# Rework of the final norm's square sum across PE, VectorE and GpSimd, with filler matmuls before it, and a reordering of weight splits and gate rows on ScalarE

A Trainium2 kernel in raw Bass, reviewed for correctness before it was run.

## The reference

~~~python
import functools
import jax, jax.numpy as jnp
from jax import lax
import numpy as np
import math
D_MODEL = 1024
BATCH = 1
SEQ = 512
DEPTH = 1
HEAD_DIM = 64
GROUP_WIDTH = D_MODEL // 4
MIX_WIDTH = 4 * GROUP_WIDTH
N_GROUP_HEADS = GROUP_WIDTH // HEAD_DIM
SHORT_CONV_K = 3
DSWA_CONFIGS = ((128, 1), (512, 4), (2048, 16))
POOL_WINDOWS = (2, 4, 8, 16)
POOL_GROUP = GROUP_WIDTH // len(POOL_WINDOWS)
ROPE_THETA = 500000.0
ROPE_DIM = HEAD_DIM // 4
Q_BLOCK = 128
MEM_LEN = 256
XA_HEADS = 4
XA_HEAD_DIM = D_MODEL // XA_HEADS
D_FF = ((8 * D_MODEL // 3 + 127) // 128) * 128
FFN_CONV_K = 3
RMS_EPS = 1e-6
NEG_INF = -1e30
FORGET_BIAS_INIT = 3.0
N_IN = 3 * GROUP_WIDTH + 3 * GROUP_WIDTH + 3 * GROUP_WIDTH + N_GROUP_HEADS + GROUP_WIDTH
def rms_norm(t, g):
    tf = t.astype(jnp.float32)
    y = tf * lax.rsqrt(jnp.mean(tf * tf, axis=-1, keepdims=True) + RMS_EPS)
    return (y * g.astype(jnp.float32)).astype(t.dtype)
def causal_depthwise_conv(t, w):
    K, C = w.shape
    return lax.conv_general_dilated(
        t, w.astype(t.dtype)[:, None, :], window_strides=(1,), padding=((K - 1, 0),),
        dimension_numbers=("NWC", "WIO", "NWC"), feature_group_count=C)
def to_heads(t):
    B, S, W = t.shape
    return t.reshape(B, S, W // HEAD_DIM, HEAD_DIM).transpose(0, 2, 1, 3)
def from_heads(t):
    B, H, S, dh = t.shape
    return t.transpose(0, 2, 1, 3).reshape(B, S, H * dh)
def rope_tables(positions):
    inv_freq = ROPE_THETA ** (-jnp.arange(0, ROPE_DIM, 2, dtype=jnp.float32) / ROPE_DIM)
    ang = positions.astype(jnp.float32)[:, None, :, None] * inv_freq
    return jnp.cos(ang), jnp.sin(ang)
def apply_partial_rope(t, cos, sin):
    tf = t.astype(jnp.float32)
    r1, r2 = jnp.split(tf[..., :ROPE_DIM], 2, axis=-1)
    rot = jnp.concatenate([r1 * cos - r2 * sin, r2 * cos + r1 * sin], axis=-1)
    return jnp.concatenate([rot, tf[..., ROPE_DIM:]], axis=-1).astype(t.dtype)
def short_conv_mixer(p, w_conv):
    h, b_gate, c_gate = jnp.split(p, 3, axis=-1)
    return b_gate * causal_depthwise_conv(c_gate * h, w_conv)
def dilated_attention(q, k, v):
    B, H, S, dh = q.shape
    nb = S // Q_BLOCK
    qb = q.reshape(B, H, nb, Q_BLOCK, dh).transpose(2, 0, 1, 3, 4)
    kf = k.astype(jnp.float32)
    vf = v.astype(jnp.float32)
    scale = dh ** -0.5
    def block(args):
        i, qi = args
        t = i * Q_BLOCK + jnp.arange(Q_BLOCK)
        qs = qi.astype(jnp.float32) * scale
        scores, values = [], []
        for window, dil in DSWA_CONFIGS:
            idx = t[:, None] - dil * jnp.arange(window // dil + 1)[None, :]
            idxc = jnp.maximum(idx, 0)
            kg = kf[:, :, idxc]
            s = jnp.einsum("bhqd,bhqnd->bhqn", qs, kg)
            scores.append(jnp.where(idx >= 0, s, NEG_INF))
            values.append(vf[:, :, idxc])
        m = functools.reduce(jnp.maximum, [s.max(axis=-1, keepdims=True) for s in scores])
        num, den = 0.0, 0.0
        for s, vg in zip(scores, values):
            e = jnp.exp(s - m)
            num = num + jnp.einsum("bhqn,bhqnd->bhqd", e, vg)
            den = den + e.sum(axis=-1, keepdims=True)
        return num / den
    o = lax.map(block, (jnp.arange(nb), qb))
    return o.transpose(1, 2, 0, 3, 4).reshape(B, H, S, dh).astype(q.dtype)
def dilated_mixer(p, cos, sin):
    q, k, v = [to_heads(t) for t in jnp.split(p, 3, axis=-1)]
    q = apply_partial_rope(q, cos, sin)
    k = apply_partial_rope(k, cos, sin)
    return from_heads(dilated_attention(q, k, v))
def forgetting_attention(q, k, v, c):
    B, H, S, dh = q.shape
    nb = S // Q_BLOCK
    qb = q.reshape(B, H, nb, Q_BLOCK, dh).transpose(2, 0, 1, 3, 4)
    cb = c.reshape(B, H, nb, Q_BLOCK).transpose(2, 0, 1, 3)
    kf = k.astype(jnp.float32)
    vf = v.astype(jnp.float32)
    kpos = jnp.arange(S)
    scale = dh ** -0.5
    def block(args):
        i, qi, ci = args
        t = i * Q_BLOCK + jnp.arange(Q_BLOCK)
        s = jnp.einsum("bhqd,bhkd->bhqk", qi.astype(jnp.float32) * scale, kf)
        s = s + ci[..., None] - c[:, :, None, :]
        s = jnp.where(kpos[None, :] <= t[:, None], s, NEG_INF)
        return jnp.einsum("bhqk,bhkd->bhqd", jax.nn.softmax(s, axis=-1), vf)
    o = lax.map(block, (jnp.arange(nb), qb, cb))
    return o.transpose(1, 2, 0, 3, 4).reshape(B, H, S, dh).astype(q.dtype)
def forgetting_mixer(p, b_f):
    G = GROUP_WIDTH
    q, k, v = to_heads(p[..., :G]), to_heads(p[..., G:2 * G]), to_heads(p[..., 2 * G:3 * G])
    logf = jax.nn.log_sigmoid(p[..., 3 * G:].astype(jnp.float32) + b_f.astype(jnp.float32))
    c = jnp.cumsum(logf, axis=1).transpose(0, 2, 1)
    return from_heads(forgetting_attention(q, k, v, c))
def pool_mixer(p, w_pool, scale):
    B, S, _ = p.shape
    pf = p.astype(jnp.float32).reshape(B, S, len(POOL_WINDOWS), POOL_GROUP)
    cs = jnp.cumsum(pf, axis=1)
    cs0 = jnp.concatenate([jnp.zeros_like(cs[:, :1]), cs], axis=1)
    t = jnp.arange(S)
    outs = []
    for g, w in enumerate(POOL_WINDOWS):
        upper = cs0[:, 1:, g]
        lower = cs0[:, jnp.maximum(t + 1 - w, 0), g]
        cnt = jnp.minimum(t + 1, w).astype(jnp.float32)[None, :, None]
        outs.append((upper - lower) / cnt - pf[:, :, g])
    z = jnp.stack(outs, axis=2)
    y = jnp.einsum("bsgc,gcd->bsgd", z, w_pool.astype(jnp.float32)).reshape(B, S, GROUP_WIDTH)
    return (y * scale.astype(jnp.float32)).astype(p.dtype)
def memory_cross_attention(xn, memn, w_q, w_kv, w_o):
    B, S, D = xn.shape
    M = memn.shape[1]
    q = (xn @ w_q).reshape(B, S, XA_HEADS, XA_HEAD_DIM)
    k, v = jnp.split(memn @ w_kv, 2, axis=-1)
    k = k.reshape(B, M, XA_HEADS, XA_HEAD_DIM)
    v = v.reshape(B, M, XA_HEADS, XA_HEAD_DIM)
    s = jnp.einsum("bshd,bmhd->bhsm", q.astype(jnp.float32), k.astype(jnp.float32)) * XA_HEAD_DIM ** -0.5
    o = jnp.einsum("bhsm,bmhd->bshd", jax.nn.softmax(s, axis=-1), v.astype(jnp.float32))
    return o.reshape(B, S, D).astype(xn.dtype) @ w_o
def conv_ffn(xn, w_up, w_conv, w_down):
    u = causal_depthwise_conv(xn @ w_up, w_conv)
    a, g = jnp.split(u, 2, axis=-1)
    return (a * jax.nn.silu(g)) @ w_down
def first_inputs(seed: int = 0) -> dict:
    key = jax.random.key(seed)
    ks = jax.random.split(key, 24)
    f32 = jnp.float32
    nrm = lambda k, shape, s: jax.random.normal(k, shape, f32) * s
    L, D, G = DEPTH, D_MODEL, GROUP_WIDTH
    x = jax.random.normal(ks[0], (BATCH, SEQ, D), f32)
    mem = jax.random.normal(ks[1], (BATCH, MEM_LEN, D), f32)
    offset = jax.random.randint(ks[2], (BATCH, 1), 0, 1024, dtype=jnp.int32)
    positions = (jnp.arange(SEQ, dtype=jnp.int32)[None, :] + offset).astype(jnp.int32)
    return {
        "x": x,
        "mem": mem,
        "positions": positions,
        "g_mix": 1.0 + nrm(ks[3], (L, D), 0.02),
        "w_in": nrm(ks[4], (L, D, N_IN), D ** -0.5),
        "b_forget": FORGET_BIAS_INIT + nrm(ks[5], (L, N_GROUP_HEADS), 0.1),
        "w_sconv": nrm(ks[6], (L, SHORT_CONV_K, G), SHORT_CONV_K ** -0.5),
        "w_pool": nrm(ks[7], (L, len(POOL_WINDOWS), POOL_GROUP, POOL_GROUP), POOL_GROUP ** -0.5),
        "pool_scale": 1.0 + nrm(ks[8], (L, G), 0.02),
        "w_out": nrm(ks[9], (L, MIX_WIDTH, D), MIX_WIDTH ** -0.5),
        "g_xa": 1.0 + nrm(ks[10], (L, D), 0.02),
        "g_mem": 1.0 + nrm(ks[11], (L, D), 0.02),
        "w_xq": nrm(ks[12], (L, D, D), D ** -0.5),
        "w_xkv": nrm(ks[13], (L, D, 2 * D), D ** -0.5),
        "w_xo": nrm(ks[14], (L, D, D), D ** -0.5),
        "g_ffn": 1.0 + nrm(ks[15], (L, D), 0.02),
        "w_up": nrm(ks[16], (L, D, 2 * D_FF), D ** -0.5),
        "w_ffconv": nrm(ks[17], (L, FFN_CONV_K, 2 * D_FF), FFN_CONV_K ** -0.5),
        "w_down": nrm(ks[18], (L, D_FF, D), D_FF ** -0.5),
        "g_final": 1.0 + nrm(ks[19], (D,), 0.02),
    }
def first_block(x, mem, positions, g_mix, w_in, b_forget, w_sconv, w_pool, pool_scale, w_out,
              g_xa, g_mem, w_xq, w_xkv, w_xo, g_ffn, w_up, w_ffconv, w_down, g_final):
    G = GROUP_WIDTH
    cos, sin = rope_tables(positions)
    h = x
    for l in range(DEPTH):
        xn = rms_norm(h, g_mix[l])
        proj = xn @ w_in[l]
        pa, pb, pc, pd = jnp.split(proj, [3 * G, 6 * G, 9 * G + N_GROUP_HEADS], axis=-1)
        ya = short_conv_mixer(pa, w_sconv[l])
        yb = dilated_mixer(pb, cos, sin)
        yc = forgetting_mixer(pc, b_forget[l])
        yd = pool_mixer(pd, w_pool[l], pool_scale[l])
        h = h + jnp.concatenate([ya, yb, yc, yd], axis=-1) @ w_out[l]
        h = h + memory_cross_attention(rms_norm(h, g_xa[l]), rms_norm(mem, g_mem[l]),
                                       w_xq[l], w_xkv[l], w_xo[l])
        h = h + conv_ffn(rms_norm(h, g_ffn[l]), w_up[l], w_ffconv[l], w_down[l])
    return rms_norm(h, g_final)
DEPTH_2 = 2
N_A = DEPTH_2 // 2
N_B = DEPTH_2 - N_A
CHUNK = 128
D_GATE = D_MODEL
N_GROUPS = 8
GROUP_DIM = D_GATE // N_GROUPS
N_HEADS = 8
V_DIM = 2 * HEAD_DIM
QK_WIDTH = N_HEADS * 2 * HEAD_DIM
V_WIDTH = N_HEADS * V_DIM
D_FF_2 = int(math.ceil(8 * D_MODEL / 3 / 256) * 256)
EPS = 1e-6
def _alibi_slopes(n):
    return np.array([2.0 ** (-8.0 * (i + 1) / n) for i in range(n)], dtype=np.float32)
def _lambda_init(layer_idx):
    return 0.8 - 0.6 * math.exp(-0.3 * layer_idx)
def rms_norm_2(x, g):
    xf = x.astype(jnp.float32)
    y = xf * lax.rsqrt(jnp.mean(xf * xf, axis=-1, keepdims=True) + EPS)
    return (y * g.astype(jnp.float32)).astype(x.dtype)
def layer_norm_gain(x, g):
    xf = x.astype(jnp.float32)
    mu = jnp.mean(xf, axis=-1, keepdims=True)
    var = jnp.mean(jnp.square(xf - mu), axis=-1, keepdims=True)
    return ((xf - mu) * lax.rsqrt(var + EPS) * g.astype(jnp.float32)).astype(x.dtype)
def swiglu(h, w_gu, w_down):
    gu = h @ w_gu
    g, u = jnp.split(gu, 2, axis=-1)
    return (jax.nn.silu(g) * u) @ w_down
def gmlp_mixer(h, w_in, v_gain, w_sp, b_sp, w_out):
    B, S, _ = h.shape
    uv = jax.nn.gelu(h @ w_in)
    u, v = jnp.split(uv, 2, axis=-1)
    v = layer_norm_gain(v, v_gain)
    v = v.reshape(B, S // CHUNK, CHUNK, N_GROUPS, GROUP_DIM)
    causal = jnp.tril(jnp.ones((CHUNK, CHUNK), dtype=w_sp.dtype))
    z = jnp.einsum('gts,bcsgd->bctgd', w_sp * causal, v)
    z = z + b_sp.T[None, None, :, :, None]
    return (u * z.reshape(B, S, D_GATE)) @ w_out
def shared_kv(x, g, w_kv):
    B, S, _ = x.shape
    kv = rms_norm_2(x, g) @ w_kv
    k = kv[..., :QK_WIDTH].reshape(B, S, N_HEADS, 2, HEAD_DIM).transpose(0, 2, 3, 1, 4)
    v = kv[..., QK_WIDTH:].reshape(B, S, N_HEADS, V_DIM).transpose(0, 2, 1, 3)
    return k, v
def diff_attention(h, k, v, w_q, lam_vecs, subln, w_o, lambda_init):
    B, S, _ = h.shape
    n_blk = S // Q_BLOCK
    q = (h @ w_q).reshape(B, S, N_HEADS, 2, HEAD_DIM)
    q = q.reshape(B, n_blk, Q_BLOCK, N_HEADS, 2, HEAD_DIM).transpose(1, 0, 3, 4, 2, 5)
    lf = lam_vecs.astype(jnp.float32)
    lam = jnp.exp(jnp.sum(lf[0] * lf[1])) - jnp.exp(jnp.sum(lf[2] * lf[3])) + lambda_init
    slopes = jnp.asarray(_alibi_slopes(N_HEADS))
    scale = HEAD_DIM ** -0.5
    kf = k.astype(jnp.float32)
    vf = v.astype(jnp.float32)
    key_pos = jnp.arange(S, dtype=jnp.int32)
    def block(args):
        qb, bi = args
        q_pos = bi * Q_BLOCK + jnp.arange(Q_BLOCK, dtype=jnp.int32)
        dist = (q_pos[:, None] - key_pos[None, :]).astype(jnp.float32)
        bias = -slopes[:, None, None] * dist[None]
        s = jnp.einsum('bhitd,bhisd->bhits', qb.astype(jnp.float32), kf) * scale
        s = s + bias[None, :, None]
        s = jnp.where((dist >= 0)[None, None, None], s, -jnp.inf)
        p = jax.nn.softmax(s, axis=-1)
        a = p[:, :, 0] - lam * p[:, :, 1]
        return jnp.einsum('bhts,bhsd->bhtd', a, vf)
    o = lax.map(block, (q, jnp.arange(n_blk, dtype=jnp.int32)))
    o = o.transpose(1, 0, 3, 2, 4).reshape(B, S, N_HEADS, V_DIM).astype(h.dtype)
    o = rms_norm_2(o, subln) * (1.0 - lambda_init)
    return o.reshape(B, S, V_WIDTH) @ w_o
def second_inputs(seed: int = 0) -> dict:
    key = jax.random.key(seed)
    ks = jax.random.split(key, 20)
    f32 = jnp.float32
    def w(k, shape, fan_in):
        return jax.random.normal(k, shape, f32) * (fan_in ** -0.5)
    def gain(k, shape):
        return 1.0 + 0.05 * jax.random.normal(k, shape, f32)
    return {
        "x": jax.random.normal(ks[0], (BATCH, SEQ, D_MODEL), f32),
        "a_norm": gain(ks[1], (N_A, D_MODEL)),
        "a_w_in": w(ks[2], (N_A, D_MODEL, 2 * D_GATE), D_MODEL),
        "a_v_norm": gain(ks[3], (N_A, D_GATE)),
        "a_w_sp": w(ks[4], (N_A, N_GROUPS, CHUNK, CHUNK), CHUNK),
        "a_b_sp": 1.0 + 0.1 * jax.random.normal(ks[5], (N_A, N_GROUPS, CHUNK), f32),
        "a_w_out": w(ks[6], (N_A, D_GATE, D_MODEL), D_GATE),
        "ffn_norm": gain(ks[7], (DEPTH_2, D_MODEL)),
        "ffn_w_gu": w(ks[8], (DEPTH_2, D_MODEL, 2 * D_FF_2), D_MODEL),
        "ffn_w_down": w(ks[9], (DEPTH_2, D_FF_2, D_MODEL), D_FF_2),
        "kv_norm": gain(ks[10], (D_MODEL,)),
        "kv_w": w(ks[11], (D_MODEL, QK_WIDTH + V_WIDTH), D_MODEL),
        "b_norm": gain(ks[12], (N_B, D_MODEL)),
        "b_w_q": w(ks[13], (N_B, D_MODEL, QK_WIDTH), D_MODEL),
        "b_lambda": 0.1 * jax.random.normal(ks[14], (N_B, 4, HEAD_DIM), f32),
        "b_subln": gain(ks[15], (N_B, V_DIM)),
        "b_w_o": w(ks[16], (N_B, V_WIDTH, D_MODEL), V_WIDTH),
        "final_norm": gain(ks[17], (D_MODEL,)),
    }
def second_block(x, a_norm, a_w_in, a_v_norm, a_w_sp, a_b_sp, a_w_out, ffn_norm, ffn_w_gu, ffn_w_down,
              kv_norm, kv_w, b_norm, b_w_q, b_lambda, b_subln, b_w_o, final_norm):
    k = v = None
    for l in range(DEPTH_2):
        if l < N_A:
            x = x + gmlp_mixer(rms_norm_2(x, a_norm[l]), a_w_in[l], a_v_norm[l],
                               a_w_sp[l], a_b_sp[l], a_w_out[l])
        else:
            j = l - N_A
            if j == 0:
                k, v = shared_kv(x, kv_norm, kv_w)
            x = x + diff_attention(rms_norm_2(x, b_norm[j]), k, v, b_w_q[j], b_lambda[j],
                                   b_subln[j], b_w_o[j], _lambda_init(l))
        x = x + swiglu(rms_norm_2(x, ffn_norm[l]), ffn_w_gu[l], ffn_w_down[l])
    return rms_norm_2(x, final_norm)
def setup_inputs(seed=0):
    out = dict(first_inputs(seed))
    for name, value in second_inputs(seed + 1).items():
        if name != "x":
            out[name + "_2"] = value
    return out
def reference(
    x, mem, positions, g_mix, w_in, b_forget, w_sconv, w_pool, pool_scale, w_out, g_xa, g_mem,
    w_xq, w_xkv, w_xo, g_ffn, w_up, w_ffconv, w_down, g_final, a_norm_2, a_w_in_2, a_v_norm_2,
    a_w_sp_2, a_b_sp_2, a_w_out_2, ffn_norm_2, ffn_w_gu_2, ffn_w_down_2, kv_norm_2, kv_w_2,
    b_norm_2, b_w_q_2, b_lambda_2, b_subln_2, b_w_o_2, final_norm_2,
):
    x = first_block(
        x, mem, positions, g_mix, w_in, b_forget, w_sconv, w_pool, pool_scale, w_out, g_xa,
        g_mem, w_xq, w_xkv, w_xo, g_ffn, w_up, w_ffconv, w_down, g_final,
    )
    return second_block(
        x, a_norm_2, a_w_in_2, a_v_norm_2, a_w_sp_2, a_b_sp_2, a_w_out_2, ffn_norm_2,
        ffn_w_gu_2, ffn_w_down_2, kv_norm_2, kv_w_2, b_norm_2, b_w_q_2, b_lambda_2, b_subln_2,
        b_w_o_2, final_norm_2,
    )
_drawn_inputs = setup_inputs
def setup_inputs(seed=0):
    import zlib
    import numpy as np
    out = dict(_drawn_inputs(seed))
    spreads = {}
    factors = {'b_forget': 64.0,
     'pool_scale': 5.366,
     'g_xa': 8.0,
     'g_mem': 8.0,
     'g_ffn': 3.279,
     'b_norm_2': 3.349,
     'b_lambda_2': 5.808,
     'b_subln_2': 3.457}
    for name, (base, spread) in spreads.items():
        noise = np.random.default_rng([zlib.crc32(name.encode()), seed]).standard_normal(out[name].shape)
        drawn = base * np.exp(spread * noise) if base else spread * noise
        out[name] = __import__('jax').numpy.asarray(drawn.astype(out[name].dtype))
    for name, factor in factors.items():
        out[name] = (out[name] * factor).astype(out[name].dtype)
    return out
~~~

## The kernel before

This version passed the check below.

Parts that the change does not touch are left out, as marked.

~~~python
import math
from contextlib import ExitStack
import numpy as np
import concourse.bass as bass
from concourse import mybir
F32 = mybir.dt.float32
F32R = mybir.dt.float32r
I32 = mybir.dt.int32
ALU = mybir.AluOpType
ACT = mybir.ActivationFunctionType
AX = mybir.AxisListType
P = 128
D = 1024
S = 512
KC = D // P
M = 256
MB = M // P
TB = S // P
HD = 64
FF = 2816
FC = FF // P
G = D // 4
GC = G // P
N_FORGET = G // HD
XA_HEADS = 4
XC = D // XA_HEADS // P
N_DIFF = 8
N_SPATIAL = 8
EPS = 1e-6
MASKED = 1e30
LINE = 128 // 4
FAR = 3.0e38
ROPE_DIM = HD // 4
ROPE_THETA = 500000.0
DILATED = ((128, 1), (512, 4), (2048, 16))
POOL_WINDOWS = (2, 4, 8, 16)
LAMBDA_INIT = 0.8 - 0.6 * math.exp(-0.3)
MIX_ITEMS = 2 * GC * 2 * TB
EARLY_PANELS = 3
XA_ITEMS = XA_HEADS * TB
XQ_FIRST = 3
XO_EARLY = (10, 10, 11, 11, 12, 12, 13, 13, 14, 15, 16, 17, 18, 19, 20, 20)
MEM_LAG = 4
DIFF_SLOTS = 4
BAND = S + S - P
LAST = 4
MEMORY_IN = {0: (0, 1), 1: (2, 3, 4), 2: (5, 6, 7)}
SPATIAL_FROM = KC - N_SPATIAL // 2
UNITS = (("w_in", 2 * KC + 5), ("w_out_early", LAST), ("mem_k", KC), ("mem_v", KC), ("w_out", LAST), ("xq", KC), ("xo_early", LAST), ("xo", LAST),
         ("up", 2 * FC), ("down", FC), ("a_v", KC), ("a_u", KC), ("a_out", KC), ("gu0", 2 * FC), ("down0", FC),
         ("kv_v", KC), ("qk", 2 * KC), ("bo_early", LAST), ("bo", LAST), ("gu1", 2 * FC), ("down1", FC))
FIRST = {}
N_UNITS = 0
# ... lines 54 to 56 left out
MOVED = (FIRST["w_out_early"], FIRST["mem_k"], FIRST["w_out"])
# ... lines 58 to 61 left out
PARAMS = (("g_mix", KC), ("g_xa", KC), ("g_mem", KC), ("g_ffn", KC), ("a_norm", KC), ("ffn_norm0", KC),
# ... lines 63 to 65 left out
AT = {}
N_PARAMS = 0
# ... lines 68 to 70 left out
CONSTS = (("ident", P), ("ones", P), ("rope_perm", P), ("causal", P), ("keep", P), ("inv_count", GC * 16),
          ("pick", 2 * N_DIFF - 1))
CAT = {}
N_CONSTS = 0
# ... lines 75 to 77 left out
TWO_PI = 2.0 * math.pi
# ... lines 79 to 82 left out
ROUNDER = 1.5 * 2.0 ** 23
PI_BELOW = 3.1415925
def bass_two_blocks(nc, weights, x_cols, mem_cols, positions, params, consts, dil_table, head_rows, alibi_table, head_picks,
                    pool_blocks, spatial, spatial_bias, lambdas, out):
    ctx = ExitStack()
    def sem(name):
        return ctx.enter_context(nc.semaphore(name))
# ... lines 90 to 100 left out
    with ctx:
        def sb(name, shape, dt=F32, where=ctx):
            return where.enter_context(nc.sbuf_tensor(name, shape, dt))
# ... lines 104 to 216 left out
        da.update(
            o=sb("da_o", [P, KC, S], F32, d_ctx),
            xb_hi=sb("xb_hi", [P, KC, S], F32R, d_ctx), xb_lo=sb("xb_lo", [P, KC, S], F32R, d_ctx),
            alibi=sb("alibi", [P, BAND], F32, d_ctx), bias=sb("da_bias", [P, 2, BAND], F32, d_ctx),
            k=squares[:, 0, :], q=squares[:, 1, :])
        at3 = attention_buffers("at3", d_ctx, S, S, S, 2 * DIFF_SLOTS, S, S)
        da["zero"] = sb("da_zero", [P, 1], F32, d_ctx)
# ... lines 224 to 232 left out
        BO_EARLY = 4 * N_DIFF - 2
        COLUMN_ITEMS = (BO_EARLY + 3, BO_EARLY + 4, BO_EARLY + 5)
        FIRST_COLUMNS = BO_EARLY - 2
# ... lines 236 to 245 left out
        ps = ctx.enter_context(nc.psum_tensor("ps", [P, 8, S], F32))
        ident = con[:, CAT["ident"]:CAT["ident"] + P]
        ones = con[:, CAT["ones"]:CAT["ones"] + P]
        causal = con[:, CAT["causal"]:CAT["causal"] + P]
        def column(name, c=0, rows=slice(0, P)):
            return par[rows, bass.ds(AT[name] + c, 1)]
        loads = stage("loaded", "input", "second", "rest", "con", "early", "tables", "later")
        N_EARLY, N_TABLES, N_MEM, N_SPATIAL_TABLES = 2, 3, 5, 2
# ... lines 254 to 261 left out
        xg_ready = sem("xg_ready")
        sq_ready = sem("squares_ready")
        summed = sem("squares_summed")
        sums_ready = sem("square_sums_ready")
# ... lines 266 to 277 left out
        a2 = stage("at2", "staged_hi", "staged", "v_staged", "scores", "least", "exps", "inv", "probs", "turned", "pt_hi", "pt",
                   "pv", "out_hi", "out")
        a3 = stage("at3", "staged_hi", "staged", "v_staged", "scores", "least", "exps", "inv", "second", "weighed", "probs",
                   "turned", "pt_hi", "pt", "pv", "out", "bias", "sq", "summed", "rms", "spread", "normed", "out_hi",
                   "out_lo")
        lams = stage("lambda", "dots", "exps_done")
        mem = stage("mem", "hi", "lo", "sq", "summed", "sums", "rms", "r", "k_ready", "values", "v_ready")
        xqs = stage("xq", "ready")
        ffn_stages = {"up": stage("up", "scaled", "tapped", "steps", "gated", "product", "hid_hi", "hid", "zero"),
                      "gu": stage("gu", "scaled", "gated", "product", "hid_hi", "hid")}
        GATED = {"gu0": 0, "gu1": FC}
        a_in = stage("a_in", "scaled", "u", "v", "steps", "v_sq", "std", "normed", "v_hi", "v_lo",
                     "w", "w_hi", "w_lo", "first", "z_done", "z", "product", "hi", "ready")
        kv = stage("kv", "v", "qk", "xb_hi", "xb", "zero")
        proj_sums = sem("residual_sums")
        early = stage("early", "first", "added")
        EARLY = tuple(name for name, _ in UNITS if name.endswith("_early"))
        ADDED = {"w_out_early": 0, "xo_early": KC, "bo_early": 3 * KC}
        FIRSTS = {"w_out_early": 0, "xo_early": KC // 2, "bo_early": 2 * KC}
        RESIDUALS = ("w_out", "xo", "down", "a_out", "down0", "bo", "down1")
        finals = stage("final", "pairs", "r_rows", "diagonal", "spread", "scaled", "stored", "copied", "late")
        NORM = {"mix": 0, "xa": 1, "ffn": 2, "first": 3, "a": 4, "ffn0": 5, "kv": 6, "ffn1": 7, "final": 8}
        SPLIT = {"mix": 0, "xa": 1, "ffn": 2, "first": 3, "ffn0": 4, "kv": 5, "ffn1": 6}
        POOL_RESULTS = (0, 1)
        HALF = (slice(0, S // 2), slice(S // 2, S))
        final = dict(squares=result, diagonal=square_sum[:], gained=squares, copy=r_cols[:])
        FINAL_BANKS = [(6 + b) % 8 for b in range(TB)]
        OPENING_BANKS = (0, 1, 4, 5, 6)
        OPENING = len(OPENING_BANKS)
        IDLE_PRODUCTS = 13
        IDLE_TURNS = {4 * N_DIFF - 9: 6, 4 * N_DIFF - 8: 5}
        ROWS = {"mix": 0, "first": 1, "a": 2, "kv": 3}
        MIX_EARLY_BANKS = (3, 2, 4, 5, 4, 5, 4, 5)
        block = ctx.enter_context(nc.Block())
        @block.sync
        def _(sp):
            sp.dma_start(par[:], params).then_inc(loads["input"], 16)
            sp.dma_start(x[:, 0:2, :], x_cols[:, 0:2, :]).then_inc(loads["input"], 16)
            sp.dma_start(w_raw[:, 0, :], weights[0]).then_inc(w_loaded[0], 16)
            sp.dma_start(x[:, 2:KC // 2, :], x_cols[:, 2:KC // 2, :]).then_inc(loads["second"], 16)
            sp.dma_start(x[:, KC // 2:, :], x_cols[:, KC // 2:, :]).then_inc(loads["rest"], 16)
            sp.dma_start(w_raw[:, 1, :], weights[1]).then_inc(w_loaded[1], 16)
            def rows(u):
                sp.wait_ge(w_ready, u - 1)
                sp.dma_start(w_raw[:, u % 2, :], weights[stored(u)]).then_inc(w_loaded[u % 2], 16)
            def rows_of(u0, u1):
                if u0 % 2 and u0 < u1:
                    rows(u0)
                    u0 += 1
                if u1 - u0 >= 4:
                    with sp.Fori(u0 // 2, u1 // 2) as i:
                        for s in range(2):
                            sp.wait_ge(w_ready, i * 2 + (s - 1))
                            sp.dma_start(w_raw[:, s, :], weights[bass.ds(i * 2 + s + stored(u0) - u0, 1), :, :].rearrange("u p n -> p (u n)")
                                         ).then_inc(w_loaded[s], 16)
                    u0 = u1 // 2 * 2
                for u in range(u0, u1):
                    rows(u)
            def last_columns(u1):
                for f in range(LAST):
                    u = u1 - LAST + f
# ... lines 339 to 359 left out
            for c in range(len(POOL_RESULTS), KC):
                sp.wait_ge(finals["scaled"], c + 1 - len(POOL_RESULTS))
                sp.dma_start(out[:, c, :], result[:, c, :]).then_inc(finals["stored"], 16)
            sp.wait_ge(finals["stored"], 16 * KC)
        @block.tensor
        def _(pe):
            def product(to, wh, wl, xh, xl, start, stop):
                nc.tensor.matmul(to, wh, xh, start=start, stop=False)
                nc.tensor.matmul(to, wh, xl, start=False, stop=False)
                return nc.tensor.matmul(to, wl, xh, start=False, stop=stop)
            def tile(s, k):
                return w_hi[:, s, k * P:(k + 1) * P], w_lo[:, s, k * P:(k + 1) * P]
# ... lines 372 to 387 left out
            def square_sums(norm, bank, rows_bank=None, sums=square_sum):
                pe.wait_ge(summed, KC * (NORM[norm] + 1))
                nc.tensor.matmul(ps[:, bank, :], ones, sums[:], start=True, stop=True).then_inc(sums_ready, 1)
                if rows_bank is not None:
                    for b in range(TB):
                        mm = nc.tensor.matmul(ps[:, rows_bank, b:b + 1], sums[:, b * P:(b + 1) * P],
                                              ones[:, 0:1], start=True, stop=True)
                    mm.then_inc(rows_sums_ready, 1)
            def values(first, u, hi, lo, n_blocks, banks, per_unit):
# ... lines 397 to 511 left out
            for u in range(u0 + 17, u0 + 21):
                values(u0 + 17, u, xg_hi, xg_lo, TB, (4, 5, 6, 7), 2)
                for c in {u0 + 17: (0, 1), u0 + 18: (2, 3)}.get(u, ()):
# ... lines 515 to 517 left out
                    nc.tensor.matmul(ps[:, 2 + c % 2, :], con[:, CAT["rope_perm"]:CAT["rope_perm"] + P],
                                     mix["proj"][:, 9 + c, :], start=True, stop=True).then_inc(rot["swapped"], 1)
                if u == u0 + 18:
                    pe.wait_ge(loads["tables"], 16 * N_TABLES)
                    pe.wait_ge(w_in["evacuated"], 17)
                    for c in range(GC):
                        pe.wait_ge(small["pooled"], c + 1)
                        nc.tensor.matmul(ps[:, c, :], rope["pool_w"][:, c, :], rope["z"][:, c, :],
                                         start=True, stop=True).then_inc(small["product"], 1)
            pe.wait_ge(gate["c"], 1)
            pe.wait_ge(rot["prod"], 4)
# ... lines 529 to 533 left out
            def early_unit(t):
                for j in (2 * t, 2 * t + 1):
                    if j == 1:
                        pe.wait_ge(gate["rows"], 1)
                    if j >= 4:
                        pe.wait_ge(early["added"], ADDED["w_out_early"] + j - 1)
                    early_column("w_out_early", j, MIX_EARLY_BANKS[j], mix["hi"], mix["lo"])
            early_unit(0)
            pe.wait_ge(w_in["v_ready"], TB)
            def gate_rows(h):
# ... lines 544 to 547 left out
                nc.tensor.matmul(ps[:, 6 + h % 2, :], rope["heads"][0:N_FORGET, h * P:(h + 1) * P],
                                 mix["c_rows"][0:N_FORGET, :], start=True, stop=True).then_inc(gate["turned"], 1)
            def group_buffers(t, names):
                return (at1[f"{name}{t // 8 % 2}"] for name in names)
# ... lines 552 to 573 left out
            def weigh(t):
# ... lines 575 to 578 left out
                if t % 8 == 0:
                    pe.wait_ge(a1["v_staged"], t // 8 + 1)
                    pe.wait_ge(early["added"], ADDED["w_out_early"] + KC)
                    pe.wait_ge(mix_ready, 4 + t // 8)
                vh, vl = group_buffers(t, ("vhi", "vlo"))
# ... lines 584 to 674 left out
            def query_half(t):
                j = t // 2
                u = u0 + XQ_FIRST + j
                if t % 2 == 0:
                    pe.wait_ge(w_ready, u + 1)
                    if j == 0:
                        pe.wait_ge(rms_ready, NORM["xa"] + 1)
                    if j >= 2:
                        pe.wait_ge(xqs["ready"], XQ_FIRST + j - 1)
# ... lines 684 to 771 left out
            for u in range(u0, u0 + 4):
                pe.wait_ge(xg_ready, KC * SPLIT["kv"] + max(4, 2 * (u - u0 + 1)))
                values(u0, u, xg_hi, xg_lo, TB, (2, 3, 4, 5), 2)
                if u == u0 + 1:
                    pe.wait_ge(xg_ready, KC * SPLIT["kv"] + 6)
                    square_sums("kv", 6, 7)
            pe.wait_ge(r_ready, NORM["kv"] + 1)
            pe.wait_ge(rows_ready, ROWS["kv"] + 1)
            pe.wait_ge(x_ready, KC * NORM["kv"])
            for u in range(u0 + 4, u0 + KC):
                values(u0 + 4, u, xg_hi, xg_lo, TB, (6, 7, 0, 1), 2)
# ... lines 783 to 812 left out
            def head_spread(h, bank):
# ... lines 814 to 818 left out
                nc.tensor.matmul(ps[:, bank, :], pick, hi, start=True, stop=False)
                nc.tensor.matmul(ps[:, bank, :], pick, lo, start=False, stop=True).then_inc(a3["spread"], 1)
            def first_columns(h):
                u = FIRST["bo_early"]
# ... lines 823 to 835 left out
            def diff_item(n):
                def scores(n):
# ... lines 838 to 845 left out
                    for k, (q_, k_) in enumerate(((qh, kh), (qh, kl), (ql, kh))):
                        for h in range(2):
                            rows = slice(HD * h, HD * h + HD)
                            mm = nc.tensor.matmul(ps[:, h, 0:w], q_[rows, block_], k_[rows, 0:w],
                                                  start=k == 0, stop=k == 2)
                            if k == 2:
                                mm.then_inc(a3["scores"], 1)
                def turn(n):
# ... lines 854 to 856 left out
                    if n in IDLE_TURNS:
                        for _ in range(IDLE_TURNS[n]):
                            nc.tensor.matmul(ps[:, 4 + n % 2, 0:P], ident, ident, start=True, stop=True)
                    pe.wait_ge(a3["probs"], n + 1)
                    for j in range(b + 1):
                        mm = nc.tensor.transpose(ps[:, 4 + n % 2, j * P:(j + 1) * P],
                                                 at3["e"][:, 2 * (n % DIFF_SLOTS), j * P:(j + 1) * P], ident)
                    mm.then_inc(a3["turned"], 1)
                def weigh(n):
# ... lines 866 to 871 left out
                    hi, lo = turned_pair(s, pair)
                    last = 2 * pair + 1
                    for j in range(last + 1):
                        cols = slice(j * P, (j + 1) * P)
                        one = j == last
                        mm = product(ps[:, 6, (2 * pair + one) * P:2 * (pair + 1) * P].rearrange("p (b n) -> p b n", n=P), vh[:, cols], vl[:, cols],
                                     hi[:, j, one:, :], lo[:, j, one:, :], j == 0, j == last)
                    mm.then_inc(a3["pv"], 1)
                if live(n - 4):
# ... lines 881 to 901 left out
                    if n % 2 == 0 and n:
                        pe.wait_ge(kv["qk"], p)
                    half_panel(qk0 + p, ps[:, 7, :], *qk_input(p), n % 2)
                if n in COLUMN_ITEMS:
                    output_column(2 + COLUMN_ITEMS.index(n))
                if live(n - 6) and n % 2:
                    weigh(n - 6)
                if 0 <= n - FIRST_COLUMNS < LAST:
                    first_columns(n - FIRST_COLUMNS)
            diff_items(diff_item, 6)
            pe.wait_ge(a3["least"], 8 * N_DIFF)
            output_column(5)
            head_sums(N_DIFF - 1)
            output_column(6, range(LAST // 2))
            heads_turned(1, 0)
            output_column(6, range(LAST // 2, LAST))
            head_spread(4, 1)
            head_spread(5, 2)
            output_column(7)
            head_spread(6, 0)
            pe.wait_ge(a3["normed"], 5)
            head_spread(7, 1)
            into_residual("bo", KC, 4, da["xb_hi"], da["xb_lo"], a3["out_lo"], lambda k: k + 1,
                          {0: (a3["pt"], 4 * N_DIFF), 2: (a3["out"], N_DIFF + 1), 3: (early["added"], ADDED["bo_early"] + KC - 1),
                           4: (a3["normed"], N_DIFF), 7: (early["added"], ADDED["bo_early"] + KC)}, LAST)
            st = ffn_stages["gu"]
            hidden("gu1", "ffn1", st, 4)
            into_residual("down1", FC, 6, ffn["hi"], ffn["lo"], st["hid"], lambda k: FC + k + 1,
                          {0: (r_ready, NORM["ffn1"] + 1), 6: (st["scaled"], 4 * FC - 1), 7: (st["scaled"], 4 * FC)})
            pe.wait_ge(x_ready, KC * (NORM["final"] - 1) + TB)
            pe.wait_ge(finals["pairs"], KC - 2)
            for b in range(TB):
                nc.tensor.matmul(ps[:, FINAL_BANKS[b], 0:1], final["squares"][:, 0, b * P:(b + 1) * P], ones[:, 0:1],
                                 start=True, stop=False)
            for b in range(TB):
                if b % 2 == 0:
                    pe.wait_ge(sq_ready, KC * (NORM["final"] + 1) + b // 2)
                mm = nc.tensor.matmul(ps[:, FINAL_BANKS[b], 0:1], final["squares"][:, KC - 1, b * P:(b + 1) * P], ones[:, 0:1],
                                      start=False, stop=True)
                if b % 2:
                    mm.then_inc(sums_ready, 1)
            pe.wait_ge(x_ready, KC * NORM["final"] + 1)
            for _ in range(2):
                nc.tensor.matmul(ps[:, 3, 0:P], ident, ident, start=True, stop=True)
            for bank in (2, 3):
                for b in range(TB):
                    pe.wait_ge(finals["diagonal"], b + 1)
                    mm = nc.tensor.matmul(ps[:, bank, b * P:(b + 1) * P], ones, final["diagonal"][:, b * P:(b + 1) * P],
                                          start=True, stop=True)
                mm.then_inc(finals["spread"], 1)
        @block.scalar
        def _(act):
            def split(u, i=None):
                if u >= N_UNITS:
                    return
                act.wait_ge(w_loaded[u % 2], at(16 * (u // 2 + 1), i, 16))
                if u >= 2:
                    act.wait_ge(used, at(u - 1, i, 2))
                nc.scalar.activation(w_hi[:, u % 2, :], w_raw[:, u % 2, :], ACT.Copy).then_inc(w_hi_ready, 1)
            def norm_input(norm, gain, finals_only=False, first_split=None):
                n = NORM[norm]
                for c in range(KC):
                    act.wait_ge(x_ready, KC * (n - 1) + c + 1)
                    if not finals_only:
                        nc.scalar.activation(xg_hi[:, c, :], x[:, c, :], ACT.Copy, scale=column(gain, c)).then_inc(xg_hi_ready, 1)
                    k = KC * n + c
                    if first_split is not None and c % 2:
                        split(first_split + c // 2)
                    if k >= 2 and not finals_only:
                        act.wait_ge(summed, k - 1)
                    if finals_only and c == KC - 1:
                        nc.scalar.activation(lam_dot[:], lam_exp[:], ACT.Sqrt)
                        for half in range(2):
                            if half:
                                act.wait_ge(x_ready, KC * n + 1)
                            nc.scalar.activation(final["squares"][:, c, HALF[half]], x[:, c, HALF[half]],
                                                 ACT.Square).then_inc(sq_ready, 1)
                        continue
                    to = final["squares"][:, c, :] if finals_only else squares[:, c % 2, :]
                    nc.scalar.activation(to, x[:, c, :], ACT.Square).then_inc(sq_ready, 1)
                    if finals_only and c in POOL_RESULTS:
                        nc.scalar.activation(final["gained"][:, POOL_RESULTS.index(c), :], x[:, c, :], ACT.Copy,
                                             scale=column("g_final", c)).then_inc(finals["copied"], 1)
            def norm_rms(norm, bank=None, rows_bank=None):
                n = NORM[norm]
                if norm == "a":
                    act.wait_ge(a_in["first"], 4)
# ... lines 989 to 992 left out
                act.wait_ge(sums_ready, n + 1)
                if norm == "final":
                    for b in range(0, TB, 2):
                        if b:
                            act.wait_ge(sums_ready, n + 2)
                        sums = ps[:, FINAL_BANKS[b]:FINAL_BANKS[b] + 2, 0:1].rearrange("p b n -> p (b n)")
                        nc.scalar.activation(rms_rows[:, b:b + 2], sums, ACT.Sqrt, bias=column("eps"), scale=1.0 / D).then_inc(rms_ready, 1)
                    return
# ... lines 1001 to 1039 left out
            for c in range(KC):
                if c == 0:
                    act.wait_ge(idle, 2)
                if c >= 2:
                    act.wait_ge(summed, c - 1)
                nc.scalar.activation(squares[:, c % 2, :], x[:, c, :], ACT.Square).then_inc(sq_ready, 1)
                if c == 2:
                    split(u0 + 2)
# ... lines 1048 to 1111 left out
            act.wait_ge(gate["c"], 1)
            act.dma_start(squares[:].rearrange("p a t -> p (a t)"), mem_cols[:, 0:4, :].rearrange("p c t -> p (c t)")
                          ).then_inc(loads["later"], 16)
            act.dma_start(square_sum[:], mem_cols[:, 4:6, :].rearrange("p c t -> p (c t)")).then_inc(loads["later"], 16)
# ... lines 1116 to 1155 left out
            def memory_out(t):
                m = t // 2 - 1
                if t % 2 == 0 and 0 <= m < 2 * KC:
                    if m in (KC + 3, KC + 7):
                        h = (m - KC) // 4
                        act.wait_ge(mem["r"], 1)
                        for b in range(MB):
                            if b == 0:
                                act.wait_ge(mem["values"], h + 1)
                            else:
                                act.wait_ge(used, FIRST["mem_k"] + m + 1)
                            nc.scalar.activation(xa["v"][:, b, h * S:(h + 1) * S], ps[:, 6 + b, :], ACT.Copy,
                                                 scale=memory["r_rows"][:, b:b + 1]).then_inc(mem["v_ready"], 1)
                    split(FIRST["mem_k"] + m + 2)
            stage_qk(0)
            stage_v(0)
            for t in range(MIX_ITEMS + 6):
                if 0 <= t - 4 < MIX_ITEMS:
                    hi(t - 4)
                if 0 <= t - 1 < MIX_ITEMS:
                    exp(t - 1)
                if t % 8 == 5 and t > 8:
                    output(t // 8 - 1)
                g = t // 8 + 1
                if t % 8 == 1 and g < 2 * GC:
                    stage_qk(g)
                if t % 8 == 6 and g < 2 * GC:
                    stage_v(g)
                for c in MEMORY_IN.get(t, ()):
                    memory_in(c)
                if t < N_FORGET:
                    gate_rows(t)
                if t < LAST:
                    split(FIRST["w_out_early"] + 2 + t)
                memory_out(t - MEM_LAG)
            into_residual("w_out", LAST, "xa", "g_xa")
            u0 = FIRST["xq"]
            split(u0 + 2)
            norm_rms("xa", 6)
            split(u0 + 3)
            def stage_part(g, name, src, scale):
                to = at2[f"{name}{g % 2}"][:].rearrange("p (a n) -> p a n", a=src.shape[1])
                nc.scalar.activation(to, src, ACT.Copy, scale=scale).then_inc(a2["staged_hi"], 1)
            def stage_qk(g):
                if g >= 2:
                    act.wait_ge(a2["scores"], TB * (g - 1))
                stage_part(g, "khi", xa["k"][:, XC * g:XC * (g + 1), :], 1.0)
                act.wait_ge(xqs["ready"], XC * (g + 1))
                stage_part(g, "qhi", xa["q"][:, XC * g:XC * (g + 1), :], -(XC * P) ** -0.5)
            def stage_v(g):
                if g >= 2:
                    act.wait_ge(a2["pv"], g - 1)
                stage_part(g, "vhi", xa["v"][:, :, XC * P * g:XC * P * (g + 1)], 1.0)
            def exp(t):
                k = t % 3
                if t >= 3:
                    act.wait_ge(a2["turned"], t - 2)
                act.wait_ge(a2["least"], t + 1)
                nc.scalar.activation(at2["e"][:, k, :], ps[:, t % 2, 0:M], ACT.Exp, scale=-1.0, bias=at2["least"][:, k:k + 1],
                                     accum_out=at2["sums"][:, k:k + 1]).then_inc(a2["exps"], 1)
            def hi(t):
                h, b = t // TB, t % TB
                act.wait_ge(a2["turned"], t + 1)
                if h >= 2 and b == 0:
# ... lines 1220 to 1257 left out
            def conv_turn(i, first):
# ... lines 1259 to 1261 left out
                for s, (src, to) in enumerate(((ffn["ua"], ffn["ta"]), (ffn["ug"], ffn["tg"]))):
# ... lines 1263 to 1269 left out
                    if s == 0 and not first:
                        conv_hidden(i, -1)
            conv_turn(None, True)
            with act.Fori(1, FC) as i:
                conv_turn(i, False)
            split(FIRST["down"] + 2)
            conv_gate(None, FC - 1)
# ... lines 1277 to 1283 left out
            for c in range(KC):
                k = KC * NORM["a"] + c
                act.wait_ge(summed, k - 1)
                nc.scalar.activation(squares[:, c % 2, :], x[:, c, :], ACT.Square, scale=column("g_first", c)).then_inc(sq_ready, 1)
                if c == KC // 2:
                    split(u0 + 2)
# ... lines 1290 to 1378 left out
            def diff_item(n):
# ... lines 1380 to 1413 left out
                if n == 8:
                    act.wait_ge(r_ready, NORM["kv"] + 1)
                    act.dma_start(square_sum[0:4, :], head_picks[0:4, 0:4 * P]).then_inc(loads["later"], 16)
                if n >= 11 and n % TB == 3:
# ... lines 1418 to 1466 left out
            norm_rms("final")
            act.wait_ge(finals["spread"], 2)
            nc.scalar.activation(final["copy"], ps[:, 3, :], ACT.Copy).then_inc(finals["copied"], 1)
            for k, c in enumerate(POOL_RESULTS):
                act.wait_ge(finals["late"], k + 1)
                act.dma_start(out[:, c, :], result[:, c, :]).then_inc(finals["stored"], 16)
        @block.vector
        def _(dve):
# ... lines 1475 to 1480 left out
            def gained(norm, gain, c):
                dve.wait_ge(xg_hi_ready, KC * SPLIT[norm] + c + 1)
                nc.vector.scalar_tensor_tensor(out=xg_lo[:, c, :], in0=x[:, c, :], scalar=column(gain, c),
                                               in1=xg_hi[:, c, :].bitcast(F32), op0=ALU.mult,
                                               op1=ALU.subtract).then_inc(xg_ready, 1)
            def norm_r(norm, rows=False):
                n = NORM[norm]
                dve.wait_ge(rms_ready, n + 1)
# ... lines 1489 to 1526 left out
            def early_sum(name, j, bank):
# ... lines 1528 to 1531 left out
                nc.vector.tensor_tensor(x[:, j, :], ps[:, bank, :], x[:, j, :], ALU.add).then_inc(early["added"], 1)
            nc.vector.memset(squares[:, 0, 0:2 * P], 0.0).then_inc(idle, 1)
            for c in range(KC):
                if c == 0:
# ... lines 1536 to 1727 left out
            for t in range(MIX_ITEMS + 6):
# ... lines 1729 to 1748 left out
                memory_out(t - MEM_LAG)
            dve.wait_ge(early["added"], ADDED["w_out_early"] + KC)
            into_residual("w_out", LAST, "xa", "g_xa", 0)
            u0 = FIRST["xq"]
# ... lines 1753 to 1882 left out
            split(u0 + 3)
            dve.wait_ge(rms_ready, NORM["first"] + 1)
            nc.vector.reciprocal(first["r"][:], square_sum[:]).then_inc(r_ready, 1)
            dve.wait_ge(rows_rms_ready, ROWS["first"] + 1)
            nc.vector.reciprocal(first["r_rows"][:], rms_rows[:]).then_inc(rows_ready, 1)
            dve.wait_ge(r_ready, NORM["first"] + 1)
            dve.wait_ge(rows_ready, ROWS["first"] + 1)
            dve.wait_ge(sums_ready, NORM["a"] + 1)
            dve.wait_ge(rows_sums_ready, ROWS["a"] + 1)
            for k, (src, to, to_rows) in enumerate(((ps[:, 0, :], first["sums"], first["sums_rows"]),
# ... lines 1893 to 1898 left out
            split(u0 + 4)
            dve.wait_ge(rms_ready, NORM["a"] + 1)
            nc.vector.reciprocal(first["sums"][:], first["sums"][:]).then_inc(a_in["first"], 1)
            dve.wait_ge(rows_rms_ready, ROWS["a"] + 1)
# ... lines 1903 to 1905 left out
            nc.vector.tensor_tensor(r_rows[:], first["sums_rows"][:], first["r_rows"][:], ALU.mult).then_inc(rows_ready, 1)
            dve.wait_ge(r_ready, NORM["a"] + 1)
            split(u0 + 5)
            split(u0 + 6)
# ... lines 1910 to 1977 left out
            for c in range(KC):
                nc.vector.scalar_tensor_tensor(out=x[:, c, :], in0=x[:, c, :], scalar=column("g_first", c), in1=first["r"][:],
                                               op0=ALU.mult, op1=ALU.mult).then_inc(x_ready, 1)
            dve.wait_ge(x_ready, KC * NORM["a"])
            into_residual("a_out", KC, "ffn0", "ffn_norm0", 0, 1)
            def swiglu(name, norm, base):
# ... lines 1984 to 2113 left out
            def head_normed(h, bank):
                dve.wait_ge(a3["spread"], 5 * (h // 4) + h % 4 + 2)
                nc.vector.scalar_tensor_tensor(out=da["o"][:, h, :], in0=da["o"][:, h, :], scalar=subln[:, 0:1],
                                               in1=ps[:, bank, :], op0=ALU.mult, op1=ALU.mult).then_inc(a3["normed"], 1)
            def head_lo(h):
                dve.wait_ge(a3["out_hi"], h + 1)
                nc.vector.tensor_tensor(da["xb_lo"][:, h, :], da["o"][:, h, :], da["xb_hi"][:, h, :].bitcast(F32),
                                        ALU.subtract).then_inc(a3["out_lo"], 1)
            def output_column(j):
                early_sum("bo_early", j, 3 if j % 2 else 7)
            diff_items(diff_item, 5)
            output_column(5)
            heads_inverse(1)
            heads_lo(1)
            split(FIRST["bo"])
            output_column(6)
            head_normed(4, 1)
            head_normed(5, 2)
            head_lo(4)
            head_lo(5)
            output_column(7)
            head_normed(6, 0)
            head_normed(7, 1)
            head_lo(6)
            head_lo(7)
            split(FIRST["bo"] + 1)
            dve.wait_ge(early["added"], ADDED["bo_early"] + KC)
            into_residual("bo", LAST, "ffn1", "ffn_norm1", 4)
            swiglu("gu1", "ffn1", 4)
            into_residual("down1", FC, "final", None, 6)
            for pair in range(TB // 2):
                dve.wait_ge(rms_ready, NORM["final"] + pair + 1)
                nc.vector.reciprocal(r_rows[:, 2 * pair:2 * pair + 2], rms_rows[:, 2 * pair:2 * pair + 2]).then_inc(finals["r_rows"], 1)
                dve.wait_ge(finals["r_rows"], pair + 1)
                for b in (2 * pair, 2 * pair + 1):
                    nc.vector.tensor_scalar(final["diagonal"][:, b * P:(b + 1) * P], ident, r_rows[:, b:b + 1], None,
                                            ALU.mult).then_inc(finals["diagonal"], 1)
            dve.wait_ge(finals["spread"], 1)
            for c in range(len(POOL_RESULTS), KC):
                nc.vector.scalar_tensor_tensor(out=result[:, c, :], in0=x[:, c, :], scalar=column("g_final", c), in1=ps[:, 2, :],
                                               op0=ALU.mult, op1=ALU.mult).then_inc(finals["scaled"], 1)
        @block.gpsimd
        def _(pool):
            def sum_squares(norm, sums=square_sum):
                n = NORM[norm]
                for c in range(KC):
                    k = KC * n + c
                    pool.wait_ge(sq_ready, k + 1)
                    if c == 0:
                        nc.gpsimd.tensor_copy(sums[:], squares[:, 0, :]).then_inc(summed, 1)
                    else:
                        pool.wait_ge(summed, k)
                        nc.gpsimd.tensor_tensor(sums[:], sums[:], squares[:, c % 2, :], ALU.add).then_inc(summed, 1)
            nc.gpsimd.memset(rope["pad"][:, 0:16], 0.0).then_inc(small["steps"], 1)
            pool.wait_ge(loads["rest"], 16)
            pool.dma_start(rope["pos"][:], positions).then_inc(loads["early"], 16)
            pool.dma_start(lam_in[:], lambdas).then_inc(loads["early"], 16)
            pool.dma_start(rope["pool_w"][:], pool_blocks).then_inc(loads["tables"], 16)
            pool.dma_start(rope["heads"][:], head_rows).then_inc(loads["tables"], 16)
            pool.dma_start(mix["dil"][:], dil_table).then_inc(loads["tables"], 16)
            sum_squares("mix")
# ... lines 2175 to 2277 left out
            for c in range(1, KC - 1):
                pool.wait_ge(sq_ready, KC * NORM["final"] + c + 1)
                if c > 1:
                    pool.wait_ge(finals["pairs"], c - 1)
                total = final["squares"][:, 0, :]
                nc.gpsimd.tensor_tensor(total, total, final["squares"][:, c, :], ALU.add).then_inc(finals["pairs"], 1)
            pool.wait_ge(finals["copied"], len(POOL_RESULTS) + 1)
            for k, c in enumerate(POOL_RESULTS):
                nc.gpsimd.tensor_tensor(result[:, c, :], final["gained"][:, k, :], final["copy"], ALU.mult).then_inc(finals["late"], 1)
    return nc
def _tiles(w):
# ... lines 2289 to 2389 left out
def kernel(**inputs):
# ... lines 2391 to 2394 left out
    for name, a in _lay_out(inputs).items():
        a = np.ascontiguousarray(a)
        arrays[f"in_{name}"] = a
        args[name] = nc.dram_tensor(f"in_{name}", a.shape, mybir.dt.from_np(a.dtype), kind="ExternalInput").ap()
    out = nc.dram_tensor("out_cols", (P, KC, S), F32, kind="ExternalOutput").ap()
# ... lines 2400 to 2403 left out
~~~

## The change

The closing RMS norm should reach its sums sooner. VectorE now folds GpSimd's partial sum of squares into the last column's squares, half by half, so that TensorE needs one closed matmul per token block instead of an accumulating pair. A few filler matmuls keep the PE array busy while it waits for those halves. On ScalarE, the weight split of the early output units is issued ahead of the gate rows so that the next panels are ready earlier.

~~~diff
--- before.py
+++ after.py
@@ -304,8 +304,9 @@
         FINAL_BANKS = [(6 + b) % 8 for b in range(TB)]
         OPENING_BANKS = (0, 1, 4, 5, 6)
         OPENING = len(OPENING_BANKS)
         IDLE_PRODUCTS = 13
+        IDLE_CLOSE = 6
         IDLE_TURNS = {4 * N_DIFF - 9: 6, 4 * N_DIFF - 8: 5}
         ROWS = {"mix": 0, "first": 1, "a": 2, "kv": 3}
         MIX_EARLY_BANKS = (3, 2, 4, 5, 4, 5, 4, 5)
         block = ctx.enter_context(nc.Block())
@@ -928,17 +929,15 @@
             hidden("gu1", "ffn1", st, 4)
             into_residual("down1", FC, 6, ffn["hi"], ffn["lo"], st["hid"], lambda k: FC + k + 1,
                           {0: (r_ready, NORM["ffn1"] + 1), 6: (st["scaled"], 4 * FC - 1), 7: (st["scaled"], 4 * FC)})
             pe.wait_ge(x_ready, KC * (NORM["final"] - 1) + TB)
-            pe.wait_ge(finals["pairs"], KC - 2)
-            for b in range(TB):
-                nc.tensor.matmul(ps[:, FINAL_BANKS[b], 0:1], final["squares"][:, 0, b * P:(b + 1) * P], ones[:, 0:1],
-                                 start=True, stop=False)
+            for _ in range(IDLE_CLOSE):
+                nc.tensor.matmul(ps[:, 3, 0:P], ident, ident, start=True, stop=True)
             for b in range(TB):
                 if b % 2 == 0:
-                    pe.wait_ge(sq_ready, KC * (NORM["final"] + 1) + b // 2)
+                    pe.wait_ge(finals["pairs"], KC - 1 + b // 2)
                 mm = nc.tensor.matmul(ps[:, FINAL_BANKS[b], 0:1], final["squares"][:, KC - 1, b * P:(b + 1) * P], ones[:, 0:1],
-                                      start=False, stop=True)
+                                      start=True, stop=True)
                 if b % 2:
                     mm.then_inc(sums_ready, 1)
             pe.wait_ge(x_ready, KC * NORM["final"] + 1)
             for _ in range(2):
@@ -1182,12 +1181,12 @@
                 if t % 8 == 6 and g < 2 * GC:
                     stage_v(g)
                 for c in MEMORY_IN.get(t, ()):
                     memory_in(c)
+                if t < LAST:
+                    split(FIRST["w_out_early"] + 2 + t)
                 if t < N_FORGET:
                     gate_rows(t)
-                if t < LAST:
-                    split(FIRST["w_out_early"] + 2 + t)
                 memory_out(t - MEM_LAG)
             into_residual("w_out", LAST, "xa", "g_xa")
             u0 = FIRST["xq"]
             split(u0 + 2)
@@ -2140,8 +2139,14 @@
             dve.wait_ge(early["added"], ADDED["bo_early"] + KC)
             into_residual("bo", LAST, "ffn1", "ffn_norm1", 4)
             swiglu("gu1", "ffn1", 4)
             into_residual("down1", FC, "final", None, 6)
+            for half in range(2):
+                if half == 0:
+                    dve.wait_ge(finals["pairs"], KC - 2)
+                dve.wait_ge(sq_ready, KC * (NORM["final"] + 1) + half)
+                last = final["squares"][:, KC - 1, HALF[half]]
+                nc.vector.tensor_tensor(last, last, final["squares"][:, 0, HALF[half]], ALU.add).then_inc(finals["pairs"], 1)
             for pair in range(TB // 2):
                 dve.wait_ge(rms_ready, NORM["final"] + pair + 1)
                 nc.vector.reciprocal(r_rows[:, 2 * pair:2 * pair + 2], rms_rows[:, 2 * pair:2 * pair + 2]).then_inc(finals["r_rows"], 1)
                 dve.wait_ge(finals["r_rows"], pair + 1)
~~~

## The check

The check is the build for the chip, then a run in the instruction-level simulator with its race detector on. The run must end, and the outputs must be finite and agree with the reference within bounds. The ways it can end:

A. it passes
B. a data race: two accesses to the same memory (SBUF, PSUM or DRAM) that nothing orders, a PSUM bank conflict among them
C. a semaphore race: a wait that different increments can meet, or an increment or clear that is not ordered with a wait and can change what the wait sees
D. deadlock or hang: instructions wait on each other for ever, whether the build finds the cycle, the simulator stops, or the run times out
E. NaN or inf turns up in an output or on the way
F. wrong values: finite, but they differ from the reference by more than the check allows
G. a read of memory that was never written or still holds another tile's data, or an access out of bounds
H. the build refuses the kernel: no space, an operand or instruction that the hardware rules do not allow, or a check of the builder such as low-precision accumulation
I. the chip stops the program with an error

## The review, before the run

**Semaphore `finals["pairs"]`.** GpSimd increments it for c = 1..6, which makes 6. VectorE waits for `KC - 2` = 6 before its first half, then adds 1 per half, giving 7 and 8. TensorE waits for `KC - 1 + b // 2`, which is 7 for b = 0, 1 and 8 for b = 2, 3. GpSimd's own waits go only to 5, and VectorE cannot increment before 6. No wait can be met by the wrong increment.

**Semaphore `sq_ready`.** ScalarE adds 7 for columns 0..6 and two for the halves of column 7, from a base of 64. The halves land at 72 and 73. VectorE waits for `KC * (NORM["final"] + 1) + half`, also 72 and 73. This matches.

**Buffer `final["squares"]` (`result`).** VectorE reads slice 0 after pairs = 6, when GpSimd's last write has landed. It updates slice 7 after ScalarE wrote that half. TensorE blocks 0, 1 lie in `HALF[0]` and blocks 2, 3 in `HALF[1]`. The later writes to `result` follow `finals["spread"]` or `finals["copied"]`, which follow these reads through sums, rms and diagonal. This is safe.

**Sum numerics and flags.** All eight squares are still summed in fp32. Each output column has one matmul with `start=True, stop=True`, so no open group is left behind.

**ScalarE reorder.** `split(FIRST["w_out_early"] + 2 + t)` waits for the load and for an earlier unit's use. For t = 0 that unit is consumed by `early_unit(0)`, which TensorE issues before its gate rows. A cycle would need `early_unit(t)` to depend on ScalarE's `gate_rows(t)`. The visible waits there are `gate["rows"]` and `early["added"]`. Some of this loop is left out, so a small risk remains.

**PSUM bank 3, the least trustworthy place.** The new filler is `nc.tensor.matmul(ps[:, 3, 0:P], ident, ident, start=True, stop=True)`, six times. Its only guard is `pe.wait_ge(x_ready, KC * (NORM["final"] - 1) + TB)`, which is 56 + 4 = 60, so only columns 0..3 of `down1` have been added into x.

The bank of each column follows from the base argument. `into_residual("down1", FC, 6, ...)` uses bank (6 + j) % 8, so columns 0..7 sit in banks 6, 7, 0, 1, 2, 3, 4, 5. The `bo` call confirms the rule. With base 4, column 3 waits for `KC - 1` early additions, which frees bank 7 of early column 6. Column 7 waits for `KC`, which frees bank 3 of early column 7. `FINAL_BANKS` = 6, 7, 0, 1 agrees too: those are exactly the banks that x_ready = 60 frees.

Bank 3 therefore holds `down1` column 5, whose VectorE read is known finished only at x_ready = 62. At 60, VectorE still has to add column 4 and then column 5. TensorE passes its wait and writes the identity product into columns 0..127 of bank 3. Nothing orders that write against VectorE's read of the same bytes.

The old code was safe because `pe.wait_ge(finals["pairs"], KC - 2)` stood before the later matmuls and implied column 6 was already added. The old bank-3 fillers also stand behind `pe.wait_ge(x_ready, KC * NORM["final"] + 1)`, which is 65. The new fillers come before both kinds of guard.

The Trainium skill's PSUM page states that TensorE and VectorE touching one bank and quadrant at once is a collision error, not an arbitration. Without any detector, column 5 for tokens 0..127 would likely be replaced by identity entries, because VectorE spends a whole column on bank 2 before reaching bank 3. The race detector should report the unordered pair first. Banks 6, 7, 0 and 1 would have been free at 60; otherwise the guard needs at least x_ready = 62.

Chances: A 6%, B 84%, C 2%, D 3%, E 0.5%, F 3%, G 0.5%, H 0.5%, I 0.5%.

Forecast: B.

## The result

The version failed with a data race.

~~~text
PsumBankConflict: PSUM bank conflict (core 0): PE WRITE(ps) and the earlier DVE READ(ps) both use PSUM bank 3, partitions 0-31, and nothing orders them: the earlier instruction is DVE instruction #1562 and engine PE is only synchronized with DVE instructions through #1560. Two engines may not access one 2048-byte PSUM bank within the same 32-partition quadrant at the same time, reads included and whether or not their bytes overlap (here partitions 0-127 on DVE and 0-127 on PE): the bank is one single-ported RAM per partition and the hardware does not arbitrate. On trn2 the NEFF runs to completion and NRT reports TRAINIUM_NC_ERROR_TYPE_PSUM_COLLISION (NRT_EXEC_COMPLETED_WITH_ERR, code 1004), a colliding read can return corrupted data and a colliding Activation or DVE write is mostly dropped; measured for every pairing of a PE write, an Activation read or write and a DVE read or write in one block, clean across quadrants and across banks. Order the two with a semaphore wait, or put them on different banks. (neuron-cc's scheduler fences such pairs, in a pass concourse does not run; Tile serializes the accesses to each PSUM bank.)
Prior Instruction I-10173 : DVE TensorTensor wait:S[units_used]>=314 out=[dt.float32@x_set+2560:[[4096, 128], [1, 512]]] in=[dt.float32@ps_set+1536:[[4096, 128], [1, 512]], dt.float32@x_set+2560:[[4096, 128], [1, 512]]] op=AluOpType.add  update:S[x_ready]++1
Current Instruction I-6079 :  PE Matmult wait:S[x_ready]>=60 out=[dt.float32@ps_set+1536:[[4096, 128], [1, 128]]] in=[dt.float32@con_set:[[687, 128], [1, 128]], dt.float32@con_set:[[687, 128], [1, 128]]] start_tensor_calc=True stop_tensor_calc=True tile_size=(128, 128) tile_position=(0, 0) 
~~~

## The repair

A later version passed the same check. Against the failing version:

~~~diff
--- before.py
+++ after.py
@@ -924,18 +924,19 @@
             head_spread(7, 1)
             into_residual("bo", KC, 4, da["xb_hi"], da["xb_lo"], a3["out_lo"], lambda k: k + 1,
                           {0: (a3["pt"], 4 * N_DIFF), 2: (a3["out"], N_DIFF + 1), 3: (early["added"], ADDED["bo_early"] + KC - 1),
                            4: (a3["normed"], N_DIFF), 7: (early["added"], ADDED["bo_early"] + KC)}, LAST)
             st = ffn_stages["gu"]
             hidden("gu1", "ffn1", st, 4)
             into_residual("down1", FC, 6, ffn["hi"], ffn["lo"], st["hid"], lambda k: FC + k + 1,
                           {0: (r_ready, NORM["ffn1"] + 1), 6: (st["scaled"], 4 * FC - 1), 7: (st["scaled"], 4 * FC)})
             pe.wait_ge(x_ready, KC * (NORM["final"] - 1) + TB)
+            pe.wait_ge(x_ready, KC * (NORM["final"] - 1) + 6)
             for _ in range(IDLE_CLOSE):
                 nc.tensor.matmul(ps[:, 3, 0:P], ident, ident, start=True, stop=True)
             for b in range(TB):
                 if b % 2 == 0:
                     pe.wait_ge(finals["pairs"], KC - 1 + b // 2)
                 mm = nc.tensor.matmul(ps[:, FINAL_BANKS[b], 0:1], final["squares"][:, KC - 1, b * P:(b + 1) * P], ones[:, 0:1],
                                       start=True, stop=True)
                 if b % 2:
                     mm.then_inc(sums_ready, 1)
~~~

## Why

The lines at fault are the six fillers, `for _ in range(IDLE_CLOSE):` with `nc.tensor.matmul(ps[:, 3, 0:P], ident, ident, start=True, stop=True)`. In the failing version they follow `pe.wait_ge(x_ready, KC * (NORM["final"] - 1) + TB)` directly. With `NORM["final"]` = 8, `KC` = 8 and `TB` = 4 that threshold is 60, the `wait:S[x_ready]>=60` printed on the Matmult. `down1` raises `x_ready` from 56, one per column for columns 0 to 6, and then to 64 and 65 (ScalarE's waits show column 7 arriving in two halves), so 60 means that columns 0 to 3 have been added.

Bank 3 holds column 5. `into_residual("down1", FC, 6, ...)` gives column j bank (6 + j) % 8. The body is left out, but the message confirms it for this column: the DVE TensorTensor reads `ps_set+1536` = 3 × 512 (bank 3) and writes `x_set+2560` = 5 × 512 (column 5). Its completion raises `x_ready` to 62. A wait for 60 therefore leaves it out by two columns. By the tool's count, PE is synchronized only through #1560, and the read is #1562.

The read's own wait, `S[units_used]>=314`, orders earlier PE work before the read. It orders nothing after the read. The checker lists the DVE read as the earlier access.

After `down1`, the old code wrote bank 3 only behind stronger waits. `pe.wait_ge(finals["pairs"], KC - 2)` implied the square of column 6, hence `x_ready` of at least 63. `pe.wait_ge(x_ready, KC * NORM["final"] + 1)`, which is 65, stood before the two older fillers. The change put bank-3 writes ahead of both kinds of wait.

The repair adds one line, `pe.wait_ge(x_ready, KC * (NORM["final"] - 1) + 6)`. It waits for 62, and the increment to 62 is the one attached to the column 5 add itself. This is a real ordering, so it cures the fault and does not merely quiet the checker. The older wait for 60 above it is now redundant.

Apart from the `finals["pairs"]` wait that no longer stands ahead of the bank-3 writes, the rest of the change needed no repair: the VectorE halves, the `finals["pairs"]` counts, the closed `start=True, stop=True` sums and the ScalarE reorder. All of it stands unchanged in the version that passed. A filler bank among 6, 7, 0 and 1, free at 60, might also have served (not run).

The evidence does not settle whether values were damaged in the failing run. The `UNITS` table sums to 315, and the read needs only 314 units used. PE still had its last unit to finish before the fillers, so the read may well have come first by timing alone. The cost of the later wait is not shown.

## On a chip

Potentially yes: the Trainium skill's PSUM page says that a TensorE write overlapping a VectorE read in one bank and quadrant raises an error (status 1004) and mostly returns wrong data to the reader, and a filler that landed before the read would put identity values into column 5. Whether the two meet on a real run is a matter of timing, which nothing shown measures; the missing order is certain from the code and the tool message.

## The review in hindsight

The review was right, at 84% for B. The deciding step was mapping the banks from the base argument, "columns 0..7 sit in banks 6, 7, 0, 1, 2, 3, 4, 5", and setting that against a threshold of 60, which covers only columns 0..3. It also named 62 as the smallest sufficient wait, which is the value that the repair uses.

One step went too far: "column 5 for tokens 0..127 would likely be replaced by identity entries, because VectorE spends a whole column on bank 2 before reaching bank 3". This assumed that PE is already at its wait when `x_ready` becomes 60. PE must first finish all of `down1`, and VectorE adds columns meanwhile. The message lists the DVE read as the earlier access, gated on 314 units when `UNITS` sums to 315. The absence of order was proved; the likely order was a guess.

## What to carry to other kernels

When filler matmuls are added or moved, treat their PSUM target as a real write: find which result last lived in that bank and the semaphore value that marks its read as finished. A wait that frees the banks of the next useful matmuls need not free the bank that the filler uses. When a change drops or moves a wait, list what that wait also ordered for every instruction that now comes earlier. A read that usually comes first by timing is still unordered.
